# Finer-grained handoffs in the attention-output evacuation and in the final norm, scaling and store

A Trainium2 kernel in raw Bass, reviewed for correctness before it was run.

## The reference

~~~python
import math
import jax, jax.numpy as jnp
from jax import lax
import numpy as np
D_MODEL = 1024
BATCH = 1
SEQ = 512
DEPTH = 2
CHUNK = 64
N_MIXERS = 2
SG_FFN = 6 * D_MODEL
SG_WIDTH = SG_FFN // 2
SG_BLOCK = 128
SG_GROUPS = 8
SG_GC = SG_WIDTH // SG_GROUPS
GLA_HEADS = 4
GLA_KD = D_MODEL // 2
GLA_VD = D_MODEL
GLA_DK = GLA_KD // GLA_HEADS
GLA_DV = GLA_VD // GLA_HEADS
GLA_RANK = 16
GLA_TAU = 16.0
GLA_IN = 2 * GLA_KD + 2 * GLA_VD + GLA_RANK
FFN_HIDDEN = ((8 * D_MODEL + 3 * 256 - 1) // (3 * 256)) * 256
EPS = 1e-6
kernel_name = "hybrid_gmlp_gla_chunk_causal_trunk"
def rmsnorm(x, g):
    xf = x.astype(jnp.float32)
    y = xf * lax.rsqrt(jnp.mean(xf * xf, axis=-1, keepdims=True) + EPS)
    return (y * g.astype(jnp.float32)).astype(x.dtype)
def layernorm(x, g, b):
    xf = x.astype(jnp.float32)
    mu = jnp.mean(xf, axis=-1, keepdims=True)
    xc = xf - mu
    y = xc * lax.rsqrt(jnp.mean(xc * xc, axis=-1, keepdims=True) + EPS)
    return (y * g.astype(jnp.float32) + b.astype(jnp.float32)).astype(x.dtype)
def sgu_mixer(h, w_in, ln_g, ln_b, w_s, b_s, w_out):
    B_, T, _ = h.shape
    z = jax.nn.gelu(h @ w_in, approximate=False)
    u, v = jnp.split(z, 2, axis=-1)
    v = layernorm(v, ln_g, ln_b)
    n = T // SG_BLOCK
    v = v.reshape(B_, n, SG_BLOCK, SG_GROUPS, SG_GC)
    chunk_id = jnp.arange(SG_BLOCK) // CHUNK
    mask = chunk_id[:, None] >= chunk_id[None, :]
    ws = jnp.where(mask[None], w_s, jnp.zeros((), w_s.dtype))
    s = jnp.einsum('gts,bnsgc->bntgc', ws, v) + b_s.T[None, None, :, :, None]
    y = u * s.reshape(B_, T, SG_WIDTH)
    return y @ w_out
def gla_mixer(h, w_in, w_g2, b_g, gn_g, w_out):
    B_, T, _ = h.shape
    proj = h @ w_in
    q, k, v, r, gz = jnp.split(
        proj, [GLA_KD, 2 * GLA_KD, 2 * GLA_KD + GLA_VD, 2 * GLA_KD + 2 * GLA_VD], axis=-1)
    log_a = jax.nn.log_sigmoid((gz @ w_g2 + b_g).astype(jnp.float32)) / GLA_TAU
    n = T // CHUNK
    def to_chunks(z, d):
        return z.astype(jnp.float32).reshape(B_, n, CHUNK, GLA_HEADS, d).transpose(1, 0, 3, 2, 4)
    qc = to_chunks(q, GLA_DK) * (GLA_DK ** -0.5)
    kc = to_chunks(k, GLA_DK)
    vc = to_chunks(v, GLA_DV)
    Gc = jnp.cumsum(to_chunks(log_a, GLA_DK), axis=3)
    causal = jnp.tril(jnp.ones((CHUNK, CHUNK), dtype=bool))
    def step(S, inp):
        qi, ki, vi, Gi = inp
        diff = Gi[:, :, :, None, :] - Gi[:, :, None, :, :]
        decay = jnp.exp(jnp.where(causal[None, None, :, :, None], diff, -jnp.inf))
        A = jnp.sum(qi[:, :, :, None, :] * ki[:, :, None, :, :] * decay, axis=-1)
        o = jnp.einsum('bhij,bhjv->bhiv', A, vi) + jnp.einsum('bhik,bhkv->bhiv', qi * jnp.exp(Gi), S)
        G_last = Gi[:, :, -1:, :]
        S = jnp.exp(G_last[:, :, 0, :])[..., None] * S + jnp.einsum(
            'bhjk,bhjv->bhkv', ki * jnp.exp(G_last - Gi), vi)
        return S, o
    S0 = jnp.zeros((B_, GLA_HEADS, GLA_DK, GLA_DV), jnp.float32)
    _, o = lax.scan(step, S0, (qc, kc, vc, Gc))
    o = o.transpose(1, 0, 3, 2, 4).reshape(B_, T, GLA_HEADS, GLA_DV)
    o = o * lax.rsqrt(jnp.mean(o * o, axis=-1, keepdims=True) + EPS) * gn_g.astype(jnp.float32)
    o = o.reshape(B_, T, GLA_VD).astype(h.dtype)
    return (jax.nn.silu(r) * o) @ w_out
def swiglu(h, w_gate, w_up, w_down):
    return (jax.nn.silu(h @ w_gate) * (h @ w_up)) @ w_down
def setup_inputs(seed: int = 0) -> dict:
    key = jax.random.key(seed)
    ks = jax.random.split(key, 24)
    na = (DEPTH + 1) // 2
    nb = DEPTH // 2
    f32 = jnp.float32
    def w(k, shape, fan_in):
        return jax.random.normal(k, shape, f32) * (fan_in ** -0.5)
    def gain(k, shape):
        return 1.0 + 0.05 * jax.random.normal(k, shape, f32)
    return {
        "x": jax.random.normal(ks[0], (BATCH, SEQ, D_MODEL), f32),
        "mix_norm": gain(ks[1], (DEPTH, D_MODEL)),
        "a_w_in": w(ks[2], (na, D_MODEL, SG_FFN), D_MODEL),
        "a_ln_g": gain(ks[3], (na, SG_WIDTH)),
        "a_ln_b": 0.02 * jax.random.normal(ks[4], (na, SG_WIDTH), f32),
        "a_w_s": w(ks[5], (na, SG_GROUPS, SG_BLOCK, SG_BLOCK), SG_BLOCK),
        "a_b_s": gain(ks[6], (na, SG_GROUPS, SG_BLOCK)),
        "a_w_out": w(ks[7], (na, SG_WIDTH, D_MODEL), SG_WIDTH),
        "b_w_in": w(ks[8], (nb, D_MODEL, GLA_IN), D_MODEL),
        "b_w_g2": w(ks[9], (nb, GLA_RANK, GLA_KD), GLA_RANK),
        "b_b_g": 0.01 * jax.random.normal(ks[10], (nb, GLA_KD), f32),
        "b_gn_g": gain(ks[11], (nb, GLA_HEADS, GLA_DV)),
        "b_w_out": w(ks[12], (nb, GLA_VD, D_MODEL), GLA_VD),
        "ffn_norm": gain(ks[13], (DEPTH, D_MODEL)),
        "ffn_w_gate": w(ks[14], (DEPTH, D_MODEL, FFN_HIDDEN), D_MODEL),
        "ffn_w_up": w(ks[15], (DEPTH, D_MODEL, FFN_HIDDEN), D_MODEL),
        "ffn_w_down": w(ks[16], (DEPTH, FFN_HIDDEN, D_MODEL), FFN_HIDDEN),
        "final_norm": gain(ks[17], (D_MODEL,)),
    }
def reference(x, mix_norm, a_w_in, a_ln_g, a_ln_b, a_w_s, a_b_s, a_w_out,
              b_w_in, b_w_g2, b_b_g, b_gn_g, b_w_out,
              ffn_norm, ffn_w_gate, ffn_w_up, ffn_w_down, final_norm):
    for i in range(DEPTH):
        h = rmsnorm(x, mix_norm[i])
        j = i // N_MIXERS
        if i % N_MIXERS == 0:
            x = x + sgu_mixer(h, a_w_in[j], a_ln_g[j], a_ln_b[j], a_w_s[j], a_b_s[j], a_w_out[j])
        else:
            x = x + gla_mixer(h, b_w_in[j], b_w_g2[j], b_b_g[j], b_gn_g[j], b_w_out[j])
        h = rmsnorm(x, ffn_norm[i])
        x = x + swiglu(h, ffn_w_gate[i], ffn_w_up[i], ffn_w_down[i])
    return rmsnorm(x, final_norm)
_drawn_inputs = setup_inputs
def setup_inputs(seed=0):
    import zlib
    import numpy as np
    out = dict(_drawn_inputs(seed))
    spreads = {}
    factors = {'a_ln_b': 4.928, 'b_b_g': 8.0, 'b_gn_g': 2.802}
    for name, (base, spread) in spreads.items():
        noise = np.random.default_rng([zlib.crc32(name.encode()), seed]).standard_normal(out[name].shape)
        drawn = base * np.exp(spread * noise) if base else spread * noise
        out[name] = __import__('jax').numpy.asarray(drawn.astype(out[name].dtype))
    for name, factor in factors.items():
        out[name] = (out[name] * factor).astype(out[name].dtype)
    return out
~~~

## The kernel before

This version passed the check below.

Parts that the change does not touch are left out, as marked.

~~~python
from contextlib import ExitStack, contextmanager
import concourse.bass as bass
from concourse import mybir
ALU = mybir.AluOpType
ACT = mybir.ActivationFunctionType
F32 = mybir.dt.float32
F32R = mybir.dt.float32r
U8 = mybir.dt.uint8
P = 128
T = 512
NW = T // P
D = 1024
ND = D // P
CH = 64
SGW = 3 * D
NG = 8
NC_SG = SGW // P
CT_G = NC_SG // NG
NH = 4
DV = D // NH
DK = D // 2 // NH
RANK = 16
TAU = 16.0
HID = 2816
EPS = 1e-6
UK = 2
UC = 512
RING = 4
LEAD = 7
GROUP = 8
LAST = HID // P - 2 * GROUP
NU = ND // UK
LEVELS = [64, 32, 16, 8, 4, 2, 1]
DIAG = len(LEVELS)
MIX0, FFN0, MIX1, FFN1, FINAL = range(5)
GAIN, LN_G, LN_B, GATE_B, GN_G, N_VEC = 0, 40, 64, 88, 92, 100
UNITS = (6 * NU
# ... lines 38 to 40 left out
SETS = []
# ... lines 42 to 58 left out
ROWSUMS = 1
INDEX = {name: n + ROWSUMS for n, (name, _) in enumerate(SETS)}
def bank(name):
    return 4 * (INDEX[name] % 2)
def units_through(name):
    return sum(n for _, n in SETS[:INDEX[name] - ROWSUMS + 1])
def turned_through(name):
    return ROWSUMS + sum(n == 0 for _, n in SETS[:INDEX[name] - ROWSUMS + 1]) + (name in ("osum", "end"))
class Count:
# ... lines 68 to 84 left out
def build_trunk(nc, x_T, weights, spatial_T, spatial_bias, vectors, w_g2, level_masks, identity, out_T):
    with ExitStack() as ctx:
        top = [(nc.sbuf_base + 31) // 32 * 32]
        def place(name, shape, dt=F32, over=None):
            at = top[0] if over is None else over
            words = 1
# ... lines 91 to 121 left out
        ps = ctx.enter_context(nc.psum_tensor("ps", [P, 8, T], F32))
# ... lines 123 to 133 left out
        G_T = region(4, NH, T)
        qk_third, _ = place("qk_third", [P, NH, T], over=at_yhi)
        QK = [region(6, NH, T), region(8, NH, T), qk_third[:]]
        qG_T = G_T
        A_T = region(10, NH, T)
# ... lines 139 to 147 left out
        def sem(name):
            return ctx.enter_context(nc.semaphore(name))
# ... lines 150 to 163 left out
        hhi_ready = sem("hhi_ready")
        hlo_ready = sem("hlo_ready")
        sq_ready = sem("sq_ready")
        sum_ready = sem("sum_ready")
        norm_sums = sem("norm_sums")
        root_ready = sem("root_ready")
        rstd_ready = sem("rstd_ready")
        dve_own = sem("dve_own")
        act_own = sem("act_own")
        pre_ready = sem("pre_ready")
        fn_ready = sem("fn_ready")
        y_ready = sem("y_ready")
        yhi_ready = sem("yhi_ready")
        ylo_ready = sem("ylo_ready")
        v_ready = sem("v_ready")
        stats_ready = sem("stats_ready")
        var_ready = sem("var_ready")
        std_ready = sem("std_ready")
        vhat_ready = sem("vhat_ready")
        softplus_ready = sem("softplus_ready")
        diff_ready = sem("diff_ready")
        exp_ready = sem("exp_ready")
        qk_ready = sem("qk_ready")
        glast_ready = sem("glast_ready")
        o_ready = sem("o_ready")
        osq_ready = sem("osq_ready")
        osq_added = sem("osq_added")
        ocopy_ready = sem("ocopy_ready")
        oroot_ready = sem("oroot_ready")
        diag_ready = sem("diag_ready")
        x_final = sem("x_final")
        gained = sem("gained")
        spread = sem("spread")
        out_ready = sem("out_ready")
        out_stored = sem("out_stored")
        block = ctx.enter_context(nc.Block())
        @block.sync
        def _(sp):
            sp.dma_start(vec[:], vectors).then_inc(vec_landed, 16)
            for k in range(NU):
                sp.dma_start(xT[:, UK * k:UK * k + UK, :], x_T[:, UK * k:UK * k + UK, :]).then_inc(x_landed[k], 16)
                sp.dma_start(raw[:, k, :], weights[k]).then_inc(landed[k], 16)
            issued = Count(RING)
            with turns(sp, UNITS // RING - 1, (issued, RING)) as i:
                for slot in range(RING):
                    sp.wait_ge(lo_ready, issued.value(1 - RING))
                    sp.dma_start(raw[:, slot, :], weights[bass.ds(i * RING + (RING + slot), 1), :, :].rearrange(
                        "u p c -> p (u c)")).then_inc(landed[slot], 16)
                    issued.add()
            for w in range(NW):
                c = slice(w * P, (w + 1) * P)
                sp.wait_ge(out_ready, w + 1)
                sp.dma_start(out_T[:, c].rearrange("(k p) t -> p k t", p=P), result[:, :, c]).then_inc(out_stored, 16)
            sp.wait_ge(out_stored, 16 * NW)
        @block.gpsimd
        def _(pool):
            nc.gpsimd.memset(ones[:], 1.0).then_inc(consts_ready, 1)
            pool.wait_ge(consts_ready, 1)
            nc.gpsimd.memset(ws_T[CH:P, :, 0:CH], 0.0).then_inc(consts_ready, 1)
            pool.wait_ge(consts_ready, 2)
            for n in range(5 * ND):
                if n == 4:
                    pool.dma_start(bias_s, spatial_bias.partition_broadcast(P)).then_inc(late_landed, 16)
                    pool.dma_start(masks_in, level_masks).then_inc(late_landed, 16)
                    pool.dma_start(ident[:], identity).then_inc(late_landed, 16)
                if n == ND:
                    pool.wait_ge(late_landed, 48)
                    nc.gpsimd.tensor_copy(masks[:], masks_in).then_inc(consts_ready, 1)
                pool.wait_ge(sq_ready, n + 1)
                if n % ND == 0:
                    nc.gpsimd.tensor_copy(sumsq[:], square[:, 0, :]).then_inc(sum_ready, 1)
                else:
                    pool.wait_ge(sum_ready, n)
                    nc.gpsimd.tensor_tensor(sumsq[:], sumsq[:], square[:, n % 2, :], ALU.add).then_inc(sum_ready, 1)
        @block.tensor
        def _(pe):
            used = Count()
            sets = Count()
            y_seen = Count()
            norms = Count()
            h_before = Count()
            def open_set():
                b = 4 * (sets.n % 2)
                if sets.i is not None or sets.n >= 2:
                    pe.wait_ge(banks_free, sets.value(-1))
                sets.add()
                return b
            def three_passes(acc, w_h, w_l, o_h, o_l, weights_stationary, start, stop):
                if weights_stationary:
                    nc.tensor.matmul(acc, w_h, o_l, start=start, stop=False)
                    nc.tensor.matmul(acc, w_h, o_h, start=False, stop=False)
                    return nc.tensor.matmul(acc, w_l, o_h, start=False, stop=stop)
# ... lines 256 to 258 left out
            def norm_matmuls(b):
                pe.wait_ge(sum_ready, norms.add() * ND)
                nc.tensor.matmul(ps[:, b + 3, :], ones[:], sumsq[:], start=True, stop=True)
                for w in range(NW):
                    m = nc.tensor.matmul(ps[:, b + 2, w:w + 1], sumsq[:, w * P:(w + 1) * P], ones[:, 0:1],
                                         start=True, stop=True)
                m.then_inc(norm_sums, 1)
            def product_set(hi, lo, nk, natural=False, tiles=4, wait_h=False, wait_y=False,
                            norm_inside=False, norm_before=False, inside=None, late_inside=None):
                b = open_set()
                for k in range(0, nk, UK):
                    pe.wait_ge(lo_ready, used.value(1))
                    if wait_h:
                        pe.wait_ge(hlo_ready, h_before.n + k + UK)
                    if wait_y:
                        pe.wait_ge(ylo_ready, y_seen.value(k + UK))
                    if inside is not None and k == UK:
                        inside()
# ... lines 277 to 279 left out
                    for t in range(tiles):
                        if norm_before and k == 0 and t == 2:
                            pe.wait_ge(root_ready, norms.n)
                        if norm_inside and k == nk - UK and t == 0:
                            pe.wait_ge(banks_free, sets.n - 1)
                            norm_matmuls(4 - b)
                        for j in range(UK):
# ... lines 287 to 297 left out
            def out_sets(nk):
                for _ in range(2):
                    product_set(y_hi, y_lo, nk, wait_y=True)
                y_seen.add(nk)
            b = open_set()
            pe.wait_ge(spatial_landed, 32)
            pe.wait_ge(consts_ready, 2)
            for n in range(2):
                m = nc.tensor.matmul(ps[:, b + n, :], ones[:], ws_T[:, 4 * n:4 * n + 4, :], start=True, stop=True)
            m.then_inc(turned, 1)
            in_set(natural=True, wait_h=True, norm_inside=True)
            in_set(natural=True, norm_before=True)
            with turns(pe, 2, (used, 2 * NU), (sets, 2)):
                in_set(natural=True)
                in_set(natural=True)
            for g in range(NC_SG // GROUP):
                for s in range(2):
                    in_set()
                    b = open_set()
                    pe.wait_ge(vhat_ready, NW)
                    for j in range(4):
                        c = g * GROUP + 4 * s + j
                        for w in range(NW):
                            m = nc.tensor.matmul(ps[:, b + j, w * P:(w + 1) * P], v_sg[:, w, c * P:(c + 1) * P],
                                                 ws_T[:, c // CT_G, :], start=True, stop=True)
                    m.then_inc(turned, 1)
                out_sets(GROUP)
            def swiglu(last=False):
                h_before.add(ND)
                in_set(wait_h=True, norm_inside=True)
                in_set(norm_before=True)
                in_set()
# ... lines 330 to 336 left out
                if not last:
                    out_sets(LAST)
                    return
                product_set(y_hi, y_lo, LAST, wait_y=True)
                b = open_set()
                pe.wait_ge(lo_ready, used.value(LAST // UK))
                for t in range(4):
                    for k in range(LAST):
# ... lines 345 to 351 left out
            h_before.add(ND)
            in_set(wait_h=True, norm_inside=True)
            in_set(tiles=1)
            z_bank = open_set()
            def gate_logits():
                pe.wait_ge(banks_free, INDEX["gz"] + 1)
                pe.wait_ge(g2_landed, 16)
                for h in range(NH):
                    m = nc.tensor.matmul(ps[:, z_bank + h, :], g2_sb[:, h * P:(h + 1) * P], gz_T, start=True,
                                         stop=True)
                m.then_inc(turned, 1)
            in_set(norm_before=True, inside=gate_logits)
            def level(item):
                b = open_set()
                pe.wait_ge(qk_ready, item + 1)
                qk = QK[item % 3]
                for h in range(NH):
                    for w in range(NW):
                        c = slice(w * P, (w + 1) * P)
                        late = qk[:, h, c].rearrange("p (n s) -> p n s", s=2 * ITEMS[item])[:, :, ITEMS[item]:]
                        m = nc.tensor.matmul(ps[:, b + h, w * P:w * P + P // 2], qk[:, h, c], late,
                                             start=True, stop=True)
                m.then_inc(turned, 1)
            in_set(natural=True)
            level(0)
# ... lines 377 to 380 left out
            b = open_set()
            pe.wait_ge(qk_ready, 6)
            pe.wait_ge(late_landed, 48)
            for h in range(NH):
                for w in range(NW - 1):
                    c = slice(w * P, (w + 1) * P)
                    m = nc.tensor.transpose(ps[:, b + h, c], QK[2][:, h, c], ident[:])
            m.then_inc(turned, 1)
            b = open_set()
            for h in range(NH):
                for w in range(NW):
                    c = slice(w * P, (w + 1) * P)
                    m = nc.tensor.matmul(ps[:, b + h, c], k_T[:, h, c], q_T[:, h, c], start=True, stop=True)
            m.then_inc(turned, 1)
            def state_updates(windows):
                b = open_set()
                pe.wait_ge(banks_free, INDEX["KT"] + 1)
                pe.wait_ge(v_ready, 8 * NW)
                for h in range(NH):
                    for n, w in enumerate(windows):
                        m = nc.tensor.matmul(ps[:, b + h, n * DV:(n + 1) * DV], k_nat[:, h, w * P:(w + 1) * P],
                                             v_gla[:, w, h * DV:(h + 1) * DV], start=True, stop=True)
                m.then_inc(turned, 1)
            state_updates((0, 1))
            level(4)
            state_updates((2,))
            in_set()
            level(6)
            level(7)
            for part in range(2):
                b = open_set()
                pe.wait_ge(banks_free, INDEX["KV1"] + 1)
                pe.wait_ge(qk_ready, 9)
                for j in range(4):
                    h, v0 = 2 * part + j // 2, j % 2 * P
                    for w in range(1, NW):
                        c = slice(w * P, (w + 1) * P)
                        nc.tensor.matmul(ps[:, b + j, c], state[:, h, w - 1, v0:v0 + P], qG_T[:, h, c],
                                         start=w == 1, stop=False)
                pe.wait_ge(banks_free, INDEX["L6"] + 1)
                for j in range(4):
                    h, v0 = 2 * part + j // 2, j % 2 * P
                    for w in range(NW):
                        c = slice(w * P, (w + 1) * P)
                        m = nc.tensor.matmul(ps[:, b + j, c], v_gla[:, w, h * DV + v0:h * DV + v0 + P], A_T[:, h, c],
                                             start=False, stop=w == NW - 1)
                m.then_inc(turned, 1)
            o_bank = open_set()
            def head_sums():
                pe.wait_ge(osq_added, 2)
                for h in range(NH):
                    for w in range(NW):
                        n = h * NW + w
                        m = nc.tensor.matmul(ps[:, o_bank + 3, n:n + 1],
                                             o_sq[h // 2][:, 2 * (h % 2), w * P:(w + 1) * P],
                                             ones[:, 0:1], start=True, stop=True)
                m.then_inc(turned, 1)
            def spread_rstd():
                pe.wait_ge(diag_ready, 1)
                for h in range(NH):
                    for w in range(NW):
                        m = nc.tensor.matmul(ps[:, o_bank + h, w * P:(w + 1) * P], ones[:],
                                             diag_o[:, h * NW + w, :], start=True, stop=True)
                m.then_inc(turned, 1)
            in_set(inside=head_sums, late_inside=spread_rstd)
            out_sets(ND)
            swiglu(last=True)
            b = open_set()
            pe.wait_ge(sum_ready, norms.add() * ND)
            for w in range(NW):
                m = nc.tensor.matmul(ps[:, b + 2, w:w + 1], sumsq[:, w * P:(w + 1) * P], ones[:, 0:1],
                                     start=True, stop=True)
            m.then_inc(norm_sums, 1)
            pe.wait_ge(diag_ready, 2)
            for w in range(NW):
                nc.tensor.matmul(ps[:, b + w, 0:P], ones[:], diag_x[:, w, :],
                                 start=True, stop=True).then_inc(spread, 1)
        @block.scalar
        def _(act):
            unit = Count()
            x_seen, pre, y_seen, norms, squares, diffs = (Count() for _ in range(6))
            def split():
                if unit.i is None and unit.n >= UNITS:
                    return
                slot, rounds = unit.n % RING, 16 * (unit.n // RING + 1)
                act.wait_ge(landed[slot], rounds if unit.i is None else unit.i * (16 * unit.per // RING) + rounds)
                if unit.i is not None or unit.n >= RING:
                    act.wait_ge(units_used, unit.value(1 - RING))
                nc.scalar.copy(w_hi[:, slot, :], raw[:, slot, :]).then_inc(hi_ready, 1)
                unit.add()
            def drain(n, piece=None):
                if piece is not None:
                    for j in range(4):
                        piece(j)
                for _ in range(n):
                    split()
            def finish_norm(b):
                act.wait_ge(norm_sums, norms.add())
                nc.scalar.activation(rstd_col[:], ps[:, b + 2, 0:NW], ACT.Sqrt, bias=eps[:, 0:1], scale=1.0 / D)
                nc.scalar.activation(rstd_row[:], ps[:, b + 3, :], ACT.Sqrt, bias=eps[:, 0:1],
                                     scale=1.0 / D).then_inc(root_ready, 1)
            def square_tile(tile):
                if squares.n > 1:
                    act.wait_ge(sum_ready, squares.n - 1)
                nc.scalar.activation(square[:, squares.n % 2, :], xT[:, tile, :], ACT.Square).then_inc(sq_ready, 1)
                squares.add()
            def upper_h(tile, gain):
# ... lines 488 to 490 left out
            def drain_out(n, gain):
                for half in range(2):
                    def piece(j):
                        if gain is None:
                            x_seen.add()
# ... lines 496 to 515 left out
            act.wait_ge(consts_ready, 1)
            nc.scalar.activation(eps[:], ones[:, 0:1], ACT.Copy, scale=EPS).then_inc(eps_ready, 1)
            act.wait_ge(vec_landed, 16)
            for tile in range(ND):
# ... lines 520 to 528 left out
            finish_norm(bank("v1"))
            act.wait_ge(rstd_ready, norms.n)
            act.wait_ge(consts_ready, 3)
            def v_set(s, col):
                split()
                for w in range(NW):
                    nc.scalar.activation(v_sg[:, w, bass.ds(col, UC)], ps[:, bank(f"v{s}") + w, :], ACT.Gelu,
                                         scale=rstd_col[:, w:w + 1]).then_inc(v_ready, 1)
            with turns(act, 2, (unit, 2 * NU)) as i:
                for s in range(2):
# ... lines 539 to 583 left out
            act.wait_ge(act_own, 2)
            nc.scalar.activation(QK[0], QK[0], ACT.Ln, bias=ones[:, 0:1]).then_inc(softplus_ready, 1)
            drain(NU - 1)
            def exponential():
# ... lines 588 to 590 left out
            for _ in range(3):
                exponential()
            nc.scalar.activation(glast[:], G_T[:, :, P - 1::P], ACT.Exp, scale=1.0 / TAU).then_inc(glast_ready, 1)
            drain(NU)
            def v_pieces(half):
                name = f"gv{half}"
                act.wait_ge(units_used, units_through(name))
                for w in range(NW):
                    nc.scalar.activation(v_gla[:, w, half * UC:(half + 1) * UC], ps[:, bank(name) + w, :], ACT.Copy,
                                         scale=rstd_col[:, w:w + 1]).then_inc(v_ready, 1)
                split()
            v_pieces(0)
            for _ in range(3):
                exponential()
            drain(NU - 1)
            v_pieces(1)
            for _ in range(2):
                exponential()
            act.wait_ge(diff_ready, 8)
            act.wait_ge(glast_ready, 1)
            nc.scalar.activation(G_T, G_T, ACT.Exp, scale=1.0 / TAU).then_inc(exp_ready, 1)
            drain(NU - 1)
            drain(1, lambda j: function(gate_T[0][:, j, :], ACT.Silu))
            for part in range(2):
                act.wait_ge(turned, turned_through(f"o{part}"))
                for j in (2, 3):
                    nc.scalar.copy(o_T[part][:, j, :], ps[:, bank(f"o{part}") + j, :]).then_inc(ocopy_ready, 1)
                act.wait_ge(ocopy_ready, 2 * part + 2)
                act.wait_ge(o_ready, 2 * part + 2)
                for j in range(4):
                    nc.scalar.activation(o_sq[part][:, j, :], o_T[part][:, j, :], ACT.Square).then_inc(osq_ready, 1)
            act.wait_ge(turned, turned_through("osum") - 1)
            nc.scalar.activation(rstd_o[:], ps[:, bank("osum") + 3, 0:NH * NW], ACT.Sqrt, bias=eps[:, 0:1],
                                 scale=1.0 / DV).then_inc(oroot_ready, 1)
            for t in range(4):
                upper_y(t, o_T[0][:, t, :])
            drain(NU - 1)
            for j in range(4):
                function(gate_T[1][:, j, :], ACT.Silu)
            for t in range(4):
                upper_y(4 + t, o_T[1][:, t, :])
            drain(NU)
            drain_out(NU, FFN1)
            swiglu("F", FINAL)
            act.wait_ge(norm_sums, norms.add())
            nc.scalar.activation(rstd_col[:], ps[:, bank("end") + 2, 0:NW], ACT.Sqrt, bias=eps[:, 0:1],
                                 scale=1.0 / D).then_inc(root_ready, 1)
        @block.vector
        def _(dve):
            unit = Count()
            drained = Count()
            sets = Count()
            x_done, h_done, pre, y_done, norms, v_seen, own, y_made = (Count() for _ in range(8))
            def split():
                if unit.i is None and unit.n >= UNITS:
                    return
                slot = unit.n % RING
# ... lines 648 to 654 left out
            def product_banks(n):
# ... lines 656 to 658 left out
                return b
            def turned_banks(name):
                b = 4 * (sets.n % 2)
                assert sets.i is not None or sets.n == INDEX[name]
                dve.wait_ge(turned, turned_through(name))
                sets.add()
                return b
# ... lines 666 to 668 left out
            def finish_norm():
                dve.wait_ge(root_ready, norms.add())
                nc.vector.reciprocal(rstd_col[:], rstd_col[:])
                nc.vector.reciprocal(rstd_row[:], rstd_row[:]).then_inc(rstd_ready, 1)
                dve.wait_ge(rstd_ready, norms.n)
            def lower_h(tile, gain):
                dve.wait_ge(hhi_ready, h_done.add())
# ... lines 676 to 713 left out
            b = 4 * (sets.n % 2)
            dve.wait_ge(turned, 1)
            nc.vector.tensor_copy(ws_rows.rearrange("p g t -> p (g t)"),
                                  ps[:, b:b + 2, :].rearrange("p a t -> p (a t)")).then_inc(banks_free, 1)
# ... lines 718 to 720 left out
            def v_set(n):
                dve.wait_ge(v_ready, v_seen.add(NW))
                split()
                for w in range(NW):
                    nc.vector.bn_stats(stats[:, w, bass.ds(n, 1), :].rearrange("p a s -> p (a s)"),
                                       v_sg[:, w, bass.ds(n * UC, UC)]).then_inc(stats_ready, 1)
                dve.sem_inc(banks_free, 1)
                drained.add(NU)
# ... lines 729 to 742 left out
            for w in range(NW):
                nc.vector.tensor_scalar(v_sg[:, w, :], v_sg[:, w, :], moments[:, w, 0:1], ln_rstd[:, w:w + 1],
                                        ALU.subtract, ALU.mult).then_inc(vhat_ready, 1)
            splits(NU - 1)
            dve.wait_ge(late_landed, 48)
            for g in range(NC_SG // GROUP):
                for s in range(2):
# ... lines 750 to 752 left out
                    for j in range(4):
                        nc.vector.tensor_tensor(pair[:, j, :], ps[:, b + j, :], rstd_row[:], ALU.mult).then_inc(
                            pre_ready, 1)
                        pre.add()
# ... lines 757 to 774 left out
                    for j in range(4):
                        nc.vector.tensor_tensor(pair[:, j, :], ps[:, b + j, :], pair[:, j, :], ALU.mult).then_inc(
                            y_ready, 1)
                        y_made.add()
# ... lines 779 to 784 left out
            def gate_up(tile0):
                def scale(j):
                    nc.vector.tensor_tensor(pair[:, 2 + j, :], ps[:, b + 2 + j, :], rstd_row[:], ALU.mult)
                    nc.vector.tensor_tensor(pair[:, j, :], ps[:, b + j, :], rstd_row[:], ALU.mult).then_inc(
                        pre_ready, 1)
                    pre.add()
                def multiply(j):
                    dve.wait_ge(fn_ready, pre.value(j - 1))
                    nc.vector.tensor_tensor(pair[:, j, :], pair[:, j, :], pair[:, 2 + j, :], ALU.mult).then_inc(
                        y_ready, 1)
                b = product_banks(NU)
# ... lines 796 to 825 left out
            dve.wait_ge(g2_landed, 16)
            nc.vector.tensor_tensor(gz_T, ps[0:RANK, b, :], rstd_row[0:RANK, :], ALU.mult).then_inc(banks_free, 1)
            splits(NU - 1)
            b = turned_banks("z")
# ... lines 830 to 860 left out
            def decayed(item):
# ... lines 862 to 864 left out
                if kind == "end":
                    nc.vector.tensor_tensor(buf, buf, k_T, ALU.mult).then_inc(qk_ready, 1)
                else:
                    early, late = halves(buf, kind)
                    nc.vector.tensor_tensor(late, late, halves(q_T, kind)[1], ALU.mult)
                    nc.vector.tensor_tensor(early, early, halves(k_T, kind)[0], ALU.mult).then_inc(qk_ready, 1)
            def take_level(name, mask):
                dve.wait_ge(banks_free, INDEX[name])
# ... lines 873 to 884 left out
                nc.vector.copy_predicated(attn, keep, acc).then_inc(banks_free, 1)
            def gate(part):
                b = product_banks(NU)
                for j in range(4):
                    nc.vector.tensor_tensor(gate_T[part][:, j, :], ps[:, b + j, :], rstd_row[:], ALU.mult).then_inc(
                        pre_ready, 1)
                    pre.add()
                dve.wait_ge(pre_ready, pre.n)
                dve.sem_inc(banks_free, 1)
            def pass_v(half):
                product_banks(NU)
                dve.wait_ge(v_ready, (6 + half + 1) * NW)
                dve.sem_inc(banks_free, 1)
            for item in range(3):
# ... lines 899 to 926 left out
            take_level("Ld", DIAG)
            b = turned_banks("KV0")
            after_own(nc.vector.tensor_copy(state[:, :, 0, :], ps[:, b:b + NH, 0:DV]))
            dve.wait_ge(glast_ready, 1)
            for h in range(NH):
                m = nc.vector.scalar_tensor_tensor(out=state[:, h, 1, :], in0=state[:, h, 0, :],
                                                   scalar=glast[:, h, 1:2], in1=ps[:, b + h, DV:2 * DV],
                                                   op0=ALU.mult, op1=ALU.add)
            m.then_inc(banks_free, 1)
            take_level("L4", 4)
            b = turned_banks("KV1")
            for h in range(NH):
                m = nc.vector.scalar_tensor_tensor(out=state[:, h, 2, :], in0=state[:, h, 1, :],
                                                   scalar=glast[:, h, 2:3], in1=ps[:, b + h, 0:DV],
                                                   op0=ALU.mult, op1=ALU.add)
            m.then_inc(banks_free, 1)
            differences(7)
            split()
            decayed(6)
            decayed(7)
            dve.wait_ge(exp_ready, 9)
            nc.vector.tensor_tensor(qG_T, G_T, q_T, ALU.mult).then_inc(qk_ready, 1)
            splits(NU - 1)
            gate(0)
            split()
            take_level("L5", 5)
            take_level("L6", 6)
            for part in range(2):
                b = turned_banks(f"o{part}")
                for j in range(2):
                    nc.vector.tensor_copy(o_T[part][:, j, :], ps[:, b + j, :]).then_inc(o_ready, 1)
                dve.wait_ge(o_ready, 2 * part + 2)
                dve.wait_ge(ocopy_ready, 2 * part + 2)
                dve.sem_inc(banks_free, 1)
                dve.wait_ge(osq_ready, 4 * part + 4)
                squares = o_sq[part].rearrange("p (h a) t -> p h a t", a=2)
                nc.vector.tensor_tensor(squares[:, :, 0, :], squares[:, :, 0, :], squares[:, :, 1, :],
                                        ALU.add).then_inc(osq_added, 1)
            def gated(t):
                o = o_T[t // 4][:, t % 4, :]
                return nc.vector.scalar_tensor_tensor(out=o, in0=o, scalar=vec[:, GN_G + t:GN_G + t + 1],
                                                      in1=gate_T[t // 4][:, t % 4, :], op0=ALU.mult, op1=ALU.mult)
            dve.wait_ge(oroot_ready, 1)
            after_own(nc.vector.reciprocal(rstd_o[:], rstd_o[:]))
            nc.vector.tensor_tensor(diag_o, ident[:].rearrange("p (n t) -> p n t", n=1).broadcast_to([P, NH * NW, P]),
                                    rstd_o[:].rearrange("p (n t) -> p n t", t=1).broadcast_to([P, NH * NW, P]),
                                    ALU.mult).then_inc(diag_ready, 1)
            for t in range(4):
                m = gated(t)
            after_own(m)
            b = turned_banks("osum")
            for t in range(ND):
                o = o_T[t // 4][:, t % 4, :]
                m = nc.vector.tensor_tensor(o, ps[:, b + t // 2, :], o, ALU.mult)
                if t < 4:
                    m.then_inc(y_ready, 1)
            after_own(m)
            dve.sem_inc(banks_free, 1)
            for t in range(4):
                lower_y(t, o_T[0][:, t, :])
            splits(NU - 1)
            gate(1)
            dve.wait_ge(fn_ready, pre.n)
            for t in range(4, ND):
                gated(t).then_inc(y_ready, 1)
            for t in range(4, ND):
                lower_y(t, o_T[1][:, t - 4, :])
            splits(NU)
            drain_out(NU, FFN1)
            swiglu(FINAL)
            dve.wait_ge(root_ready, norms.add())
            after_own(nc.vector.reciprocal(rstd_col[:], rstd_col[:]))
            nc.vector.tensor_tensor(diag_x, ident[:].rearrange("p (n t) -> p n t", n=1).broadcast_to([P, NW, P]),
                                    rstd_col[:].rearrange("p (n t) -> p n t", t=1).broadcast_to([P, NW, P]),
                                    ALU.mult).then_inc(diag_ready, 1)
            b = bank("end")
            dve.wait_ge(gained, ND)
            for w in range(NW):
                c = slice(w * P, (w + 1) * P)
                dve.wait_ge(spread, w + 1)
                nc.vector.tensor_tensor(result[:, :, c], ps[:, b + w:b + w + 1, 0:P].broadcast_to([P, ND, P]), result[:, :, c],
                                        ALU.mult).then_inc(out_ready, 1)
ITEMS = [64, 32, 16, 8, 4, "end", 2, 1]
def _tiles(w, col, width):
    return [w[k * P:(k + UK) * P, col:col + width].reshape(UK, P, width) for k in range(0, w.shape[0], UK)]
def _weight_stream(np, a_w_in, a_w_out, b_w_in, b_w_out, gate, up, down):
    units = []
    def one(w, col, k0=0, nk=None):
        nk = w.shape[0] // P if nk is None else nk
        for k in range(k0, k0 + nk, UK):
            units.append(w[k * P:(k + UK) * P, col:col + UC].reshape(UK, P, UC).transpose(1, 0, 2))
    def swiglu(g, u, d):
        for s in range(11):
            for k in range(0, ND, UK):
                both = [w[k * P:(k + UK) * P, s * 256:(s + 1) * 256].reshape(UK, P, 256) for w in (g, u)]
                units.append(np.concatenate(both, axis=2).transpose(1, 0, 2))
            if s in (3, 7):
                for half in range(2):
                    one(d, half * UC, (s - 3) * 2, GROUP)
        for half in range(2):
            one(d, half * UC, 2 * GROUP, LAST)
    for s in range(6):
        one(a_w_in, SGW + s * UC)
    for g in range(NC_SG // GROUP):
        one(a_w_in, 2 * g * UC)
        one(a_w_in, (2 * g + 1) * UC)
        for half in range(2):
            one(a_w_out, half * UC, g * GROUP, GROUP)
    swiglu(gate[0], up[0], down[0])
    low_rank = np.zeros((D, UC), b_w_in.dtype)
    low_rank[:, 0:RANK] = b_w_in[:, 6 * UC:6 * UC + RANK]
    one(b_w_in, 0)
# ... lines 1039 to 1046 left out
def kernel(**inputs):
# ... lines 1048 to 1072 left out
    args = {n: nc.dram_tensor(n, v.shape, mybir.dt.from_np(v.dtype), kind="ExternalInput").ap()
            for n, v in arrays.items()}
    out_T = nc.dram_tensor("out_T", (D, T), F32, kind="ExternalOutput").ap()
# ... lines 1076 to 1079 left out
~~~

## The change

The change shortens two serial stretches of the trunk. Attention-output PSUM banks 0 to 2 of each part are each announced on a new semaphore `o_bank_done`, so the Vector and Scalar engines can copy alternate banks while the tensor engine still fills the later ones. In the final norm, the last squared tile goes straight into the row sums by PSUM accumulation and skips the GpSimd add. The diagonal matrices are built one window at a time, and the result is scaled and stored in half-window pieces.

~~~diff
--- before.py
+++ after.py
@@ -184,8 +184,9 @@
         diff_ready = sem("diff_ready")
         exp_ready = sem("exp_ready")
         qk_ready = sem("qk_ready")
         glast_ready = sem("glast_ready")
+        o_bank_done = sem("o_bank_done")
         o_ready = sem("o_ready")
         osq_ready = sem("osq_ready")
         osq_added = sem("osq_added")
         ocopy_ready = sem("ocopy_ready")
@@ -211,18 +212,20 @@
                         "u p c -> p (u c)")).then_inc(landed[slot], 16)
                     issued.add()
             for w in range(NW):
                 c = slice(w * P, (w + 1) * P)
-                sp.wait_ge(out_ready, w + 1)
-                sp.dma_start(out_T[:, c].rearrange("(k p) t -> p k t", p=P), result[:, :, c]).then_inc(out_stored, 16)
-            sp.wait_ge(out_stored, 16 * NW)
+                for half in range(2):
+                    sp.wait_ge(out_ready, 2 * w + half + 1)
+                    sp.dma_start(out_T[half * UC:(half + 1) * UC, c].rearrange("(k p) t -> p k t", p=P),
+                                 result[:, 4 * half:4 * half + 4, c]).then_inc(out_stored, 16)
+            sp.wait_ge(out_stored, 32 * NW)
         @block.gpsimd
         def _(pool):
             nc.gpsimd.memset(ones[:], 1.0).then_inc(consts_ready, 1)
             pool.wait_ge(consts_ready, 1)
             nc.gpsimd.memset(ws_T[CH:P, :, 0:CH], 0.0).then_inc(consts_ready, 1)
             pool.wait_ge(consts_ready, 2)
-            for n in range(5 * ND):
+            for n in range(5 * ND - 1):
                 if n == 4:
                     pool.dma_start(bias_s, spatial_bias.partition_broadcast(P)).then_inc(late_landed, 16)
                     pool.dma_start(masks_in, level_masks).then_inc(late_landed, 16)
                     pool.dma_start(ident[:], identity).then_inc(late_landed, 16)
@@ -423,9 +426,9 @@
                     for w in range(NW):
                         c = slice(w * P, (w + 1) * P)
                         m = nc.tensor.matmul(ps[:, b + j, c], v_gla[:, w, h * DV + v0:h * DV + v0 + P], A_T[:, h, c],
                                              start=False, stop=w == NW - 1)
-                m.then_inc(turned, 1)
+                    m.then_inc(o_bank_done if j < 3 else turned, 1)
             o_bank = open_set()
             def head_sums():
                 pe.wait_ge(osq_added, 2)
                 for h in range(NH):
@@ -445,15 +448,17 @@
             in_set(inside=head_sums, late_inside=spread_rstd)
             out_sets(ND)
             swiglu(last=True)
             b = open_set()
-            pe.wait_ge(sum_ready, norms.add() * ND)
+            for tiles_in, squares in ((sum_ready, sumsq[:]), (sq_ready, square[:, (ND - 1) % 2, :])):
+                pe.wait_ge(tiles_in, norms.n * ND + ND - (tiles_in is sum_ready))
+                for w in range(NW):
+                    m = nc.tensor.matmul(ps[:, b + 2, w:w + 1], squares[:, w * P:(w + 1) * P], ones[:, 0:1],
+                                         start=tiles_in is sum_ready and w == 0,
+                                         stop=tiles_in is sq_ready and w == NW - 1)
+            m.then_inc(norm_sums, 1)
             for w in range(NW):
-                m = nc.tensor.matmul(ps[:, b + 2, w:w + 1], sumsq[:, w * P:(w + 1) * P], ones[:, 0:1],
-                                     start=True, stop=True)
-            m.then_inc(norm_sums, 1)
-            pe.wait_ge(diag_ready, 2)
-            for w in range(NW):
+                pe.wait_ge(diag_ready, w + 2)
                 nc.tensor.matmul(ps[:, b + w, 0:P], ones[:], diag_x[:, w, :],
                                  start=True, stop=True).then_inc(spread, 1)
         @block.scalar
         def _(act):
@@ -611,10 +616,13 @@
             nc.scalar.activation(G_T, G_T, ACT.Exp, scale=1.0 / TAU).then_inc(exp_ready, 1)
             drain(NU - 1)
             drain(1, lambda j: function(gate_T[0][:, j, :], ACT.Silu))
             for part in range(2):
-                act.wait_ge(turned, turned_through(f"o{part}"))
-                for j in (2, 3):
+                for j in (1, 3):
+                    if j == 1:
+                        act.wait_ge(o_bank_done, 3 * part + j + 1)
+                    else:
+                        act.wait_ge(turned, turned_through(f"o{part}"))
                     nc.scalar.copy(o_T[part][:, j, :], ps[:, bank(f"o{part}") + j, :]).then_inc(ocopy_ready, 1)
                 act.wait_ge(ocopy_ready, 2 * part + 2)
                 act.wait_ge(o_ready, 2 * part + 2)
                 for j in range(4):
@@ -951,10 +959,12 @@
             split()
             take_level("L5", 5)
             take_level("L6", 6)
             for part in range(2):
-                b = turned_banks(f"o{part}")
-                for j in range(2):
+                b = bank(f"o{part}")
+                sets.add()
+                for j in (0, 2):
+                    dve.wait_ge(o_bank_done, 3 * part + j + 1)
                     nc.vector.tensor_copy(o_T[part][:, j, :], ps[:, b + j, :]).then_inc(o_ready, 1)
                 dve.wait_ge(o_ready, 2 * part + 2)
                 dve.wait_ge(ocopy_ready, 2 * part + 2)
                 dve.sem_inc(banks_free, 1)
@@ -995,18 +1005,20 @@
             drain_out(NU, FFN1)
             swiglu(FINAL)
             dve.wait_ge(root_ready, norms.add())
             after_own(nc.vector.reciprocal(rstd_col[:], rstd_col[:]))
-            nc.vector.tensor_tensor(diag_x, ident[:].rearrange("p (n t) -> p n t", n=1).broadcast_to([P, NW, P]),
-                                    rstd_col[:].rearrange("p (n t) -> p n t", t=1).broadcast_to([P, NW, P]),
-                                    ALU.mult).then_inc(diag_ready, 1)
+            for w in range(NW):
+                nc.vector.tensor_scalar(diag_x[:, w, :], ident[:], rstd_col[:, w:w + 1], None,
+                                        ALU.mult).then_inc(diag_ready, 1)
             b = bank("end")
             dve.wait_ge(gained, ND)
             for w in range(NW):
                 c = slice(w * P, (w + 1) * P)
                 dve.wait_ge(spread, w + 1)
-                nc.vector.tensor_tensor(result[:, :, c], ps[:, b + w:b + w + 1, 0:P].broadcast_to([P, ND, P]), result[:, :, c],
-                                        ALU.mult).then_inc(out_ready, 1)
+                for half in range(2):
+                    piece = result[:, 4 * half:4 * half + 4, c]
+                    nc.vector.tensor_tensor(piece, ps[:, b + w:b + w + 1, 0:P].broadcast_to([P, 4, P]), piece,
+                                            ALU.mult).then_inc(out_ready, 1)
 ITEMS = [64, 32, 16, 8, 4, "end", 2, 1]
 def _tiles(w, col, width):
     return [w[k * P:(k + UK) * P, col:col + width].reshape(UK, P, width) for k in range(0, w.shape[0], UK)]
 def _weight_stream(np, a_w_in, a_w_out, b_w_in, b_w_out, gate, up, down):
~~~

## The check

The check is the build for the chip, then a run in the instruction-level simulator with its race detector on. The run must end, and the outputs must be finite and agree with the reference within bounds. The ways it can end:

A. it passes
B. a data race: two accesses to the same memory (SBUF, PSUM or DRAM) that nothing orders, a PSUM bank conflict among them
C. a semaphore race: a wait that different increments can meet, or an increment or clear that is not ordered with a wait and can change what the wait sees
D. deadlock or hang: instructions wait on each other for ever, whether the build finds the cycle, the simulator stops, or the run times out
E. NaN or inf turns up in an output or on the way
F. wrong values: finite, but they differ from the reference by more than the check allows
G. a read of memory that was never written or still holds another tile's data, or an access out of bounds
H. the build refuses the kernel: no space, an operand or instruction that the hardware rules do not allow, or a check of the builder such as low-precision accumulation
I. the chip stops the program with an error

## The review, before the run

**Bank handoff, counts.** PE runs `m.then_inc(o_bank_done if j < 3 else turned, 1)`, so `o_bank_done` reaches 1, 2, 3 in part 0 and 4, 5, 6 in part 1.
- DVE waits for `3 * part + j + 1` with j = 0 and 2, which is 1 and 3, then 4 and 6.
- ACT waits for 2 and then 5 at j = 1, and for `turned` at j = 3.
- Each value is that of the bank being read. Only PE increments, in matmul order.
- `turned` still rises once per part.

**Bank handoff, PSUM.** PE writes bank b+1 or later while DVE reads b, and the next part uses the other four banks. No bank has two engines on it at once.

DVE no longer waits on `turned` here, but `dve.wait_ge(ocopy_ready, 2 * part + 2)` still precedes `sem_inc(banks_free, 1)`. ACT's j = 3 copy sits behind `turned`, so the banks are released only after every matmul and all four copies. `sets.add()` keeps the assertion in `turned_banks("osum")` true.

**Place that deserves the least trust: where `o_T` lies.** Its placement is not shown, and its copies now start before the part's matmuls end.
- `o_T[0]` was already written while part 1 could still read `v_gla`, `A_T`, `state` and `qG_T`, so a conflicting overlay there is unlikely.
- `o_T[1]` was formerly written only after everything. It is now written once bank 0 of part 1 is done.
- By then every `state` and `qG_T` matmul has finished, because the first j loop precedes the second. Those two regions, and the retired `QK` regions, are safe hosts.
- Only an overlay on `A_T` or `v_gla` would race. The `QK[0]` and `QK[1]` regions are free by then, since PE has waited for `INDEX["L6"] + 1`, and are the natural choice. This cannot be closed from the visible code.

**`o_sq` and later readers.** ACT squares only after both `ocopy_ready` and `o_ready` reach `2 * part + 2`, so the new split of tiles (1, 3 against 0, 2) is covered.

**Final sums, counts.** Four norms precede the last, so `norms.n` is 4. The waits are `sum_ready` ≥ 39 and `sq_ready` ≥ 40.
- The pool loop runs `5 * ND - 1` = 39 trips and gives exactly 39.
- No visible wait needs 40. `square_tile` asks for at most 38.
- Tile 39 lands in `square[:, 1, :]`, which matches `(ND - 1) % 2`, and no later square overwrites it.

**Final sums, accumulation.** Only the first matmul has `start`. By the Trainium skill's PSUM page, it clears the written bits of the whole bank over the quadrants written. Columns 1 to 3 then overwrite, and the second pass adds in all four columns. The `o` sets already rely on the same behaviour: w = 2, 3 and later w = 0 are written with `start=False` after a start at w = 1.

**Final diagonals.** `diag_o` gives 1 and the four `tensor_scalar` calls give 2 to 5. PE waits for `w + 2`, which is 2 to 5.
- `after_own` orders the reciprocal before its use as a scalar operand.
- The w = 2 spread reuses the sums bank b+2, but its diagonal follows `root_ready`, hence ACT's read of that bank.
- `diag_x` is written after `norm_sums`, so an overlay on `square` or `sumsq` would also be safe.

**Spread and result.** DVE reads bank b+w after `spread` ≥ w+1 while PE writes a later bank. `gained` ≥ 8 still guards `result`.

**Stores.** `out_ready` reaches 8, and SP waits for `2 * w + half + 1`, 1 to 8, in the order DVE produces the pieces. Half 0 is rows 0 to 511 and tiles 0 to 3; half 1 is rows 512 to 1023 and tiles 4 to 7. Eight DMAs at 16 make 128 = `32 * NW`, and only the total is awaited.

**Build and numerics.** Broadcast and slice shapes agree at [128, 4, 128]. `tensor_scalar` with `None` as second scalar and one op is a small signature risk. The sums stay fp32 with one term reordered. No engine waits on a later step of its own consumer, so no cycle appears.

A 0.80, B 0.09, C 0.01, D 0.02, E 0.01, F 0.03, G 0.01, H 0.03, I 0.00

Forecast: A

## The result

The version passed the check.

## Which parts matter

Each of these was run through the same check:

- the change without its part at lines 215 to 224 (from `sp.wait_ge(out_ready, w + 1)`) of the kernel before: failed with a data race ("RaceCondition: Single-core race (core 0) / WRITE(sumsq_58) without proper synchronization with prior op READ(sumsq_58) which is PE instruction #6051, but this WRITE is only synchronized with PE instructions through #6050. / Prior Instruction I-6603 :  PE Matmult wait:S[sum_ready]>=39 out=[dt.float32@ps_set+3072:[[4096, 128], [1, 1]]] in=[dt.float32@ones_62_set:[[128, 128], [1, 1]], dt.float32@sumsq_58_set:[[512, 128], [1, 128]]] start_tensor_calc=True stop_tensor_calc=False tile_size=(128, 128) tile_position=(0, 0) ")
- the change without its part at lines 449 to 616 (from `pe.wait_ge(sum_ready, norms.add() * ND)`) of the kernel before: failed with a data race ("PsumBankConflict: PSUM bank conflict (core 0): Activation READ(ps) and the earlier DVE READ(ps) both use PSUM bank 2, partitions 0-31, and nothing orders them: the earlier instruction is DVE instruction #572 and engine Activation is only synchronized with DVE instructions through #570. Two engines may not access one 2048-byte PSUM bank within the same 32-partition quadrant at the same time, reads included and whether or not their bytes overlap (here partitions 0-127 on DVE and 0-127 on Activation): the bank is one single-ported RAM per partition and the ")
- the change without its part at lines 999 to 1008 (from `nc.vector.tensor_tensor(diag_x, ident[:].rearrange("p (n t) -> p n t",`) of the kernel before: deadlocked ("DeadlockException: Deadlock detected! / simulate(): machine quiescent with 20 timeline(s) still parked — deadlock: /   core 0 I-137: parked on SemWait { wait: SyncWait { sync_type: semaphore, id: 154, ant_name: Some("out_ready"), wait_mode: sem_ge_imm, wait_value: Some(2), wait_reg: None }, receive_overhead_ns: 0 }")

## Why

**Final row sums, last tile.** The pool loop `for n in range(5 * ND - 1)` makes 39 trips. `sumsq` therefore stops at the seventh tile of the last norm, and PE adds the eighth straight from `square[:, (ND - 1) % 2, :]`.

PE waits for `sum_ready` ≥ 4·8 + 8 − 1 = 39, then for `sq_ready` ≥ 40. The first tool message prints `wait:S[sum_ready]>=39`, which confirms that `norms.n` is 4.

The run without the part at lines 215 to 224 shows that the shorter loop is needed for ordering. A fortieth trip (n = 39) waits only for `sq_ready` ≥ 40 and `sum_ready` ≥ 39. Nothing ties it to the PE read that starts at the same `sum_ready` value. The detector reported the write of `sumsq` against that PE matmul. That run also restored the old stores, and no separate result for them is shown.

**Slot 1 of `square`.** The last tile, index 39, lands in slot 1. Before writing it, `square_tile` waits for `sum_ready` ≥ 38, so pool trip 37, the previous reader of that slot, is done. No later square overwrites the slot while PE reads it.

**Accumulation flags.** Only the w = 0 matmul of the first pass has `start`. The Trainium skill's PSUM page says that such a matmul clears the written bits of the whole bank over its quadrants. Columns 1 to 3 then overwrite, and the second pass adds in all four.

Keeping `start=True` on every first-pass column, as the old loop did, would let column 3 clear the bits of columns 0 to 2. On a chip, their second pass would then overwrite and keep only the last tile's squares (not run).

**Attention-output banks.** PE signals banks 0 to 2 of each part on `o_bank_done` and bank 3 on `turned`. DVE waits for 1 and 3, then 4 and 6; ACT waits for 2, then 5. A stride of 4 per part would ask for 7 where only 6 exist (not run).

Nothing orders the two readers' copies within a part, so they must also choose different banks: DVE takes `(0, 2)` and ACT takes `(1, 3)`. The run without the part at lines 449 to 616 gave ACT its old `(2, 3)` again. It failed with a bank conflict between two reads of bank 2. The same part held the PE side of the final norm, so that run says nothing about restoring the PE side alone.

Release is still safe: `sem_inc(banks_free, 1)` follows `ocopy_ready`, and ACT's second copy follows `turned`.

**Final diagonals and stores.** `diag_o` brings `diag_ready` to 1, and the four window diagonals bring it to 2 through 5. PE waits for `w + 2`. `out_ready` gets eight increments, and SP waits for 1 to 8.

The run without the part at lines 999 to 1008 restored one increment for all diagonals, so `diag_ready` ends at 2. In code order:
- PE issues the w = 0 spread, then waits for 3.
- DVE, after its one increment for the final diagonals, scales window 0 and waits for `spread` ≥ 2.
- SP, after its first half-window store, waits for `out_ready` ≥ 2.

The message prints SP's wait. The PE and DVE stops are inferred from the counts. Even without the PE stop, `out_ready` would end at 4 against SP's 8.

**Bank b+2 used twice.** The output offset 3072 in the first tool message is bank 6, so b is 4. The w = 2 spread rewrites that bank after ACT has read it. The chain is `root_ready`, the reciprocal, then `diag_ready`.

**Not settled.** No run left out the `o_bank_done` increments or the DVE copies. The placement of `o_T` is in lines left out. The pass, with its race detector, is the only evidence for it.

## On a chip

No chip run is shown. The Trainium skill's PSUM page gives as measured on trn2 both the whole-bank clearing by the first matmul and the collision error between any two engines on one bank and quadrant, so the accumulation and the split of banks should carry over. Whether the earlier handoffs save time on a chip rests on nothing shown.

## The review in hindsight

The forecast of a pass was right. It rested in good part on counts that hold: `o_bank_done` 1 to 6, `sum_ready` 39 against 39 pool trips, `diag_ready` 2 to 5, `out_ready` 1 to 8 and 128 for the stores. The reading of the single `start` flag followed the PSUM rule.

Two arguments were thinner than the runs show they should be. "No bank has two engines on it at once" was argued from PE against DVE. The banks of DVE (0, 2) and ACT (1, 3) were listed for the counts and under `o_sq`, but not set against each other as PSUM reads, though the run that restored `(2, 3)` failed exactly on those two readers.

The 39 trips were treated as a count that satisfies a wait. That a fortieth trip would write `sumsq` under PE's read was not said, and the first run failed there.

Naming the placement of `o_T` as the least trusted place was fair: the lines that fix it are left out, and the review said it could not close the point.

## What to carry to other kernels

When one wait for a whole set becomes one per bank, check that the readers on different engines own disjoint banks or are ordered, because two reads of one bank and quadrant at the same time conflict as well. When a consumer takes over a producer's last step, shorten the producer's loop too, and look for a leftover trip that would write what the consumer now reads. When increments are made finer, change producer and waiter together and count both to the end. When PSUM columns of one bank accumulate in several passes, check that the first matmul there carries the start flag and that no later one in that bank and quadrant carries it while a column there still has terms to add.
